# A change to a kernel

A Trainium2 kernel in raw Bass. Each change is traced through the code before it is run; then its result is given, and at the end why.

## The inputs

From the reference program:

~~~python
D_MODEL = 1024
BATCH = 1
SEQ = 256
DEPTH = 2
HEAD_DIM = 64
N_MIX_HEADS = D_MODEL // HEAD_DIM
CONV_WIDTH = D_MODEL // 4
CONV_GROUPS = CONV_WIDTH // HEAD_DIM
RET_HEADS = (N_MIX_HEADS - CONV_GROUPS) // 2
MOBA_HEADS = N_MIX_HEADS - CONV_GROUPS - RET_HEADS
RET_WIDTH = RET_HEADS * HEAD_DIM
MOBA_WIDTH = MOBA_HEADS * HEAD_DIM
IN_COLS = 4 * RET_WIDTH + 3 * MOBA_WIDTH + 3 * CONV_WIDTH
CONV_K = 3
RET_CHUNK = 128
MOBA_BLOCK = 256
MOBA_TOPK = 3
MOBA_Q_CHUNK = 16
REL_BUCKETS = 32
REL_MAX_DIST = 128
ROPE_BASE = 10000.0
D_FF = 256 * ((8 * D_MODEL // 3 + 255) // 256)
DN_ALPHA = (2.0 * DEPTH) ** 0.25
DN_BETA = (8.0 * DEPTH) ** -0.25
LN_EPS = 1e-5
F32 = jnp.float32
CTX_LEN = 256
GRID_W = 64
N_Q_HEADS = 8
N_KV_HEADS = 2
GQA_GROUP = N_Q_HEADS // N_KV_HEADS
Q_WIDTH = N_Q_HEADS * HEAD_DIM
KV_WIDTH = N_KV_HEADS * HEAD_DIM
CONV_WIDTH_2 = D_MODEL - Q_WIDTH
CONV_KERNEL = 31
IN_COLS_2 = Q_WIDTH + 2 * KV_WIDTH + 2 * CONV_WIDTH_2
Q_BLOCK = 128
def setup_inputs(seed=0):
    out = dict(first_inputs(seed))
    for name, value in second_inputs(seed + 1).items():
        if name != "x":
            out[name + "_2"] = value
    return out
def setup_inputs(seed=0):
    import zlib
    import numpy as np
    out = dict(_drawn_inputs(seed))
    spreads = {}
    factors = {'rel_bias': 3.522,
     'q_gain_2': 8.0,
     'k_gain_2': 8.0,
     'conv_b_2': 3.861,
     'ln_g_2': 4.602,
     'ln_b_2': 5.14,
     'beta_attn_2': 5.265,
     'beta_conv_2': 5.383,
     'final_g_2': 2.825}
    for name, (base, spread) in spreads.items():
        noise = np.random.default_rng([zlib.crc32(name.encode()), seed]).standard_normal(out[name].shape)
        drawn = base * np.exp(spread * noise) if base else spread * noise
        out[name] = __import__('jax').numpy.asarray(drawn.astype(out[name].dtype))
    for name, factor in factors.items():
        out[name] = (out[name] * factor).astype(out[name].dtype)
    return out
~~~

## The kernel

This version passes the check below. Parts that the changes do not touch are left out, as marked.

~~~python
from contextlib import ExitStack
import concourse.bass as bass
import numpy as np
from concourse import mybir
F32 = mybir.dt.float32
I32 = mybir.dt.int32
U32 = mybir.dt.uint32
ALU = mybir.AluOpType
ACT = mybir.ActivationFunctionType
AX = mybir.AxisListType.X
P = 128
D = 1024
# ... lines 13 to 17 left out
RET_H, MOBA_H = 6, 6
# ... lines 19 to 21 left out
FT = FF // P
# ... lines 23 to 32 left out
EH, EK, TOPK = 8, 128, 16
PICKS = EH * TOPK
N_EXP = EK * EK
LOW = -3.0e38
RING = 8
# ... lines 38 to 86 left out
def program(nc, A, out):
    with ExitStack() as ctx:
# ... lines 89 to 97 left out
        row_landed = [sem(f"row_landed{i}") for i in range(RING)]
# ... lines 99 to 134 left out
        catT_ready = sem("catT_ready")
# ... lines 136 to 143 left out
        conv_done = sem("conv_done")
# ... lines 145 to 150 left out
        dots_ready = sem("dots_ready")
        gelu_ready = sem("gelu_ready")
# ... lines 153 to 156 left out
        rel_dram = nc.dram_tensor("rel_dram", (MOBA_H, 2 * S - 1), F32, kind="Internal")
        bias_dram = nc.dram_tensor("bias_dram", (P, MOBA_H * 3 * P), F32, kind="Internal").ap()
# ... lines 159 to 171 left out
        ROWS = sbuf("ROWS", [P, RING, D])
        H = sbuf("H", [P, TT, D])
        ACC = sbuf("ACC", [P, TT, D])
        PROD = sbuf("PROD", [P, D])
        IDX = sbuf("IDX", [P, TT, PICKS], I32)
        IDXS = sbuf("IDXS", [P, 2, RING2], I32)
        WGT = sbuf("WGT", [P, TT, PICKS])
        DOT = sbuf("DOT", [P, TT, PICKS])
# ... lines 180 to 184 left out
        COEF = sbuf("COEF", [P, TT, PICKS])
# ... lines 186 to 223 left out
        BESIDE = (lambda k: ROWS[:, k, :], row_landed, RING)
        ALONE = (lambda k: W[:, k // 4, (k % 4) * D:(k % 4 + 1) * D], row_landed2, RING2)
        def gather_rows(pool, ring, table, src, n0, n=PICKS):
            slot, landed, size = ring
            with pool.Fori(0, n // (2 * size)) as e:
                for half in range(2):
                    pool.wait_ge(rows_used, e * 2 * size + n0 + half * size + 1)
                    nc.gpsimd.tensor_copy(IDXS[:, half, 0:size], src(e * 2 + half)).then_inc(idx_copied, 1)
                    for k in range(size):
                        pool.wait_ge(rows_used, e * 2 * size + n0 + half * size + k + 1)
                        pool.sem_inc(gather_issued, 1)
                        if k == 0:
                            pool.wait_ge(idx_copied, e * 2 + n0 // size + half + 1)
                            pool.sem_inc(gather_issued, 1)
                        nc.gpsimd.indirect_dma_start(
                            slot(k), None, tables[table], bass.IndirectOffsetOnAxis(IDXS[:, half, k:k + 1], 0),
                        ).then_inc(landed[k], 16)
        def dot_step(dve, ring, h, k, n, before):
            slot, landed, size = ring
            dve.wait_ge(landed[k], (n + before) * 16 + 16)
            nc.vector.tensor_tensor_reduce(slot(k), slot(k), h, 1.0, 0.0, ALU.mult, ALU.add,
                                           DOTS[:, k:k + 1]).then_inc(rows_used, 1)
        def dots_out(dve, ring, dots, n, link):
            size = ring[2]
            dve.wait_ge(rows_used, n * size + 2 * size)
            link(nc.vector.tensor_copy(dots, DOTS[:, 0:size]))
        def dot_round(dve, ring, h, dots, n, before, link):
            for k in range(ring[2]):
                dot_step(dve, ring, h, k, n, before)
            dots_out(dve, ring, dots, n, link)
        def sum_round(dve, ring, acc, coef, n, before):
            slot, landed, size = ring
            for k in range(size):
                dve.wait_ge(landed[k], (n + before) * 16 + 16)
                dve.wait_ge(rows_used, n * size + size + k)
                nc.vector.scalar_tensor_tensor(acc, slot(k), coef(k), acc, ALU.mult, ALU.add).then_inc(rows_used, 1)
# ... lines 260 to 296 left out
        with ExitStack() as ph:
            SCR = sbuf("SCR", [16, P], at=ph)
            SCS = sbuf("SCS", [16, P], at=ph)
            REL = sbuf("REL", [REL_BUCKETS + 1, MOBA_H], at=ph)
            BUCK = sbuf("BUCK", [REL_BUCKETS + 1, 2 * S - 1], at=ph)
            RELT = sbuf("RELT", [MOBA_H, 2 * S - 1], at=ph)
            HANK = sbuf("HANK", [P, MOBA_H, 3 * P], at=ph)
            BIAS = sbuf("BIASS", [P, MOBA_H, 3 * P], at=ph)
            with nc.Block() as block:
                groups = Groups()
                @block.tensor
                def _(pe):
# ... lines 309 to 317 left out
                    nc.tensor.matmul(PS[0:MOBA_H, b, 0:2 * S - 1], REL[:], BUCK[:], start=True,
# ... lines 319 to 322 left out
                    for h in range(MOBA_H):
# ... lines 324 to 338 left out
                def _(act):
# ... lines 340 to 342 left out
                    nc.scalar.copy(RELT[:], PS[0:MOBA_H, 1, 0:2 * S - 1]).then_inc(act_step, 1)
# ... lines 344 to 346 left out
                    for h in range(MOBA_H):
                        for first, n, o in ((P, P, 0), (0, 2 * P, P)):
                            src = bass.AP(rel_dram, h * (2 * S - 1) + first, [[1, P], [1, n]])
                            act.dma_start(HANK[:, h, o:o + n], src).then_inc(late_rows_loaded, 16)
                    mod_act(act, groups, 0)
                    for h in range(MOBA_H):
                        act.wait_ge(groups_done, groups.of("bias", h))
                        nc.scalar.copy(BIAS[:, h, :], PS[:, groups.at["bias", h, "bank"], 0:3 * P]).then_inc(score_read, 1)
                    act.wait_ge(score_read, MOBA_H)
# ... lines 356 to 371 left out
        def stream_buffers(ph, latent):
# ... lines 373 to 375 left out
            B["T1"] = PROD[:, 0:TT * 320].rearrange("p (t n) -> p t n", t=TT)
# ... lines 377 to 404 left out
            B["J"] = sbuf("J", [P, 2, PICKS], U32, at=ph)
            B["JF"] = sbuf("JF", [P, 2, PICKS], at=ph)
            B["EI"] = sbuf("EI", [P, 2 + TT, PICKS], at=ph)
# ... lines 408 to 414 left out
        def stream_pe(pe, groups, B, latent):
# ... lines 416 to 500 left out
            transposes(pe, banks, groups, "yT", lambda t, k: B["Y"][:, t, k * P:(k + 1) * P], 4, catT_ready, 0)
            pe.wait_ge(catT_ready, 2)
            for half in range(2):
# ... lines 504 to 514 left out
                if half == 0:
                    pe.wait_ge(merged_ready, 2)
                    transposes(pe, banks, groups, "oT", lambda t, k: B["O"][:, t, k * P:(k + 1) * P], 4, catT_ready, 2)
                    pe.wait_ge(catT_ready, 4)
# ... lines 519 to 583 left out
        def stream_act(act, groups, B, l, latent):
# ... lines 585 to 644 left out
            for name, k0, beta in (("yT", 4, TAPS2 + 2), ("oT", 0, TAPS2 + 1)):
                for j in range(2):
# ... lines 647 to 650 left out
                    ins.then_inc(catT_ready, 1)
# ... lines 652 to 679 left out
        def stream_dve(dve, link, groups, B, SRC, l, latent):
# ... lines 681 to 691 left out
            def sum_squares(src, width, n=TT):
                i = cur["stat"] % 2
                for t in range(n):
                    ins = nc.vector.tensor_tensor_reduce(PROD[:, 0:width], src(t), src(t), 1.0, 0.0, ALU.mult,
# ... lines 696 to 748 left out
            if latent:
                for h in range(KVH):
                    nc.vector.tensor_copy(B["KT"][:, h, 0:S], KTC[:].rearrange("p l h s -> p (l h) s")[:, bass.ds(l * KVH + h, 1), :].rearrange("p o s -> p (o s)"))
                link(nc.vector.tensor_copy(B["V"][:, 0:TT, :], VC[:].rearrange("p l t n -> p l (t n)")[:, bass.ds(l, 1), :].rearrange("p o n -> p (o n)").rearrange("p (t n) -> p t n", t=TT)))
            dve.sem_inc(rot_ready, 1)
# ... lines 754 to 915 left out
        with ExitStack() as ph:
            PROJ = sbuf("PROJ1", [P, TT, QKV1], at=ph)
            DEC = sbuf("DEC", [P, RET_H, 3 * P], at=ph)
            BIAS = sbuf("BIAS", [P, MOBA_H, 3 * P], at=ph)
            PP = sbuf("PP", [P, 4 * 3 * P], at=ph)
            CF = sbuf("CF", [P, 6 * S], at=ph)
# ... lines 922 to 925 left out
            NM = sbuf("NM1", [P, 2 * MOBA_H], at=ph)
            SUM = sbuf("SUM1", [P, 2, 2 * MOBA_H], at=ph)
# ... lines 928 to 941 left out
            APAD = CF[:, 0:4 * (S + 2)].rearrange("p (i j s) -> p i j s", i=2, j=2)
            HC = PP[:, 0:1024].rearrange("p (i j s) -> p i j s", i=2, j=2)
            HG = [PP[:, 1024:1536].rearrange("p (j s) -> p j s", j=2), PROJ[:, 0, 2048:2560].rearrange("p (j s) -> p j s", j=2)]
            PAIRS = FT // 2
# ... lines 946 to 949 left out
            V_ROUNDS = PICKS // RING
            with nc.Fori(0, L) as l:
                with nc.Block() as block:
                    groups = Groups()
                    taken = {}
                    @block.tensor
                    def _(pe):
# ... lines 957 to 985 left out
                        for h in range(RET_H + 1):
                            if h < RET_H:
# ... lines 988 to 1003 left out
                        for i in range(MOBA_H + 2):
                            if i < MOBA_H:
# ... lines 1006 to 1011 left out
                            if 1 <= i <= MOBA_H:
# ... lines 1013 to 1030 left out
                        transposes(pe, banks, groups, "yT", lambda t, k: YR[:, t, k * P:(k + 1) * P], 3, catT_ready, 0)
                        pe.wait_ge(merged_ready, 2)
                        transposes(pe, banks, groups, "oT", lambda t, k: YM[:, t, k * P:(k + 1) * P], 3, catT_ready, 2)
                        pe.wait_ge(catT_ready, 4)
# ... lines 1035 to 1076 left out
                        with pe.Fori(0, (PAIRS - 3) // 2) as it:
# ... lines 1078 to 1080 left out
                        taken["per"] = groups.n - at_loop
                        groups.n += taken["per"] * ((PAIRS - 3) // 2 - 1)
                        up(PAIRS - 1, 0, 0)
                        down(PAIRS - 2, 1, 0)
                        down(PAIRS - 1, 0, 0, last=True)
                    @block.sync
                    def _(sp):
# ... lines 1088 to 1094 left out
                            load(c)
                        sp.dma_start(DEC[:].rearrange("p h n -> p (h n)"), A["decay"]).then_inc(consts_loaded, 16)
                        sp.dma_start(BIAS[:].rearrange("p h n -> p (h n)"), bias_dram).then_inc(consts_loaded, 16)
                        for c in range(4, 10):
                            sp.wait_ge(groups_done, groups.of(*last[c - 4]))
                            load(c)
                        up_v = A["w_up"].rearrange("l (k p) (h f n) -> l f h p k n", p=P, h=2, n=2 * P)[l]
                        down_v = A["w_down"].rearrange("l (f j p) n -> l f p j n", p=P, j=2)[l]
                        def load_up(i, r):
                            for half in range(2):
                                sp.dma_start(wslot(r, DK, 512)[:, :, half * 2 * P:(half + 1) * 2 * P], up_v[i, half]
                                             ).then_inc(up_loaded[r], 16)
                        def load_down(i, r):
                            sp.dma_start(wslot(2 + r, 2, D), down_v[i]).then_inc(down_loaded[r], 16)
                        sp.wait_ge(groups_done, groups.of("u", 3))
                        load_down(0, 0)
                        sp.wait_ge(groups_done, groups.of("u", 5))
                        load_down(1, 1)
                        sp.wait_ge(groups_done, groups.of("ms", MOBA_H - 1))
                        for i, name in enumerate(("ln1_g", "ln1_b")):
                            sp.dma_start(PROJ[:, i, 0:D], A[name].rearrange("(o l) n -> l o n", o=1)[l].to_broadcast([P, D])
                                         ).then_inc(late_rows_loaded, 16)
                        sp.wait_ge(groups_done, groups.of("mix", 0, 1))
                        load_up(0, 0)
                        sp.wait_ge(groups_done, groups.of("mix", 1, 1))
                        load_up(1, 1)
                        for i, name in enumerate(("ln2_g", "ln2_b")):
                            sp.dma_start(PROJ[:, i, D:2 * D], A[name].rearrange("(o l) n -> l o n", o=1)[l].to_broadcast([P, D])
                                         ).then_inc(rows_loaded, 16)
                        per = taken["per"]
                        sp.wait_ge(groups_done, groups.of("up", 0, 1))
                        load_up(2, 0)
                        sp.wait_ge(groups_done, groups.of("down", 0))
                        load_down(2, 0)
                        with sp.Fori(0, (PAIRS - 3) // 2) as it:
                            sp.wait_ge(groups_done, it * per + groups.of("up", 1, 1))
                            load_up(it * 2 + 3, 1)
                            sp.wait_ge(groups_done, it * per + groups.of("down", 1))
                            load_down(it * 2 + 3, 1)
                            sp.wait_ge(groups_done, it * per + groups.of("up", 2, 1))
                            load_up(it * 2 + 4, 0)
                            sp.wait_ge(groups_done, it * per + groups.of("down", 2))
                            load_down(it * 2 + 4, 0)
                        sp.wait_ge(rows_used, RING + 2 * PICKS)
                        sp.dma_start(cs_dram[l], PROD[:]).then_inc(stored, 16)
                        sp.wait_ge(stored, 16)
                    @block.scalar
                    def _(act):
                        def bank(*name):
                            act.wait_ge(groups_done, groups.of(*name))
                            return groups.at[name + ("bank",)]
                        for j in range(DK // 2):
                            b = bank("xT", j)
                            nc.scalar.copy(XT[:, 2 * j:2 * j + 2, :].rearrange("p k s -> p (k s)"), PS[:, b, :]).then_inc(xT_ready, 1)
                        for c, (o, n) in enumerate(PROJ_CH):
                            for t in range(TT):
                                b = bank("proj", c, t)
                                nc.scalar.copy(PROJ[:, t, o:o + n], PS[:, b, 0:n]).then_inc(proj_ready, 1)
                        for j in range(6):
                            b = bank("u", j)
                            nc.scalar.copy(CONV[:, j, :], PS[:, b, 0:S]).then_inc(conv_in_ready, 1)
                        act.wait_ge(proj_ready, TT * NPC)
                        nc.scalar.activation(PROJ[:, :, RG:RG + RW], PROJ[:, :, RG:RG + RW], ACT.Silu).then_inc(silu_ready, 1)
                        act.wait_ge(rot_ready, 1)
                        for j in range(3):
                            b = bank("mqk", j)
                            nc.scalar.copy(MT(2 * j), PS[:, b, 0:S])
                            nc.scalar.copy(MT(2 * j + 1), PS[:, b, S:2 * S]).then_inc(qkT_ready, 1)
                        for j in range(3):
                            b = bank("rqk", j)
                            nc.scalar.copy(RT[:, 2 * j:2 * j + 2, :].rearrange("p k s -> p (k s)"), PS[:, b, :]).then_inc(qkT_ready, 1)
                        root(act, TT * RET_H, 0, 1.0 / HD, 0)
                        for i in range(MOBA_H):
                            act.wait_ge(max_ready, i + 1)
                            nc.scalar.activation(PR[:, i % 2, 0:P], PR[:, i % 2, 0:P], ACT.Exp, bias=NM[:, 2 * i:2 * i + 1],
                                                 accum_out=SUM[:, 0, i:i + 1])
                            nc.scalar.activation(PR[:, i % 2, P:3 * P], PR[:, i % 2, P:3 * P], ACT.Exp, bias=NM[:, 2 * i + 1:2 * i + 2],
                                                 accum_out=SUM[:, 0, MOBA_H + i:MOBA_H + i + 1]).then_inc(probs_ready, 1)
                        for name, k0 in (("yT", 0), ("oT", 3)):
                            for j in range(2):
# ... lines 1175 to 1186 stand in the diff
                            if i >= 2:
                                act.wait_ge(conv_done, i + lap)
                            nc.scalar.copy(APAD[:, r, :, 2:2 + S], PS[:, 2 * r, :].rearrange("p (j s) -> p j s", j=2)).then_inc(up_read, 1)
                            act.wait_ge(conv_done, i + 2 + lap)
                            nc.scalar.activation(HC[:, r], HC[:, r], ACT.Gelu).then_inc(gelu_done, 1)
                        act.wait_ge(conv_done, 1)
                        hidden(0, 0, 0, 0)
                        hidden(1, 1, 0, 0)
                        with act.Fori(0, (PAIRS - 3) // 2) as it:
                            hidden(2, 0, it * 2, it * per)
                            hidden(3, 1, it * 2, it * per)
                        hidden(PAIRS - 1, 0, 0, 0)
                        root(act, TT, 2, 1.0, 0)
                    @block.vector
                    def _(dve):
                        link = dve_chain(dve)
                        dve.sem_inc(rows_used, RING)
                        link(nc.vector.tensor_copy(PROD[:], H[:].rearrange("p t d -> p (t d)")[:, bass.ts(l, D)]))
                        link(nc.vector.tensor_copy(COEF[:, 1, :], WGT[:].rearrange("p t d -> p (t d)")[:, bass.ts(l, PICKS)]))
                        nc.vector.tensor_scalar(ALPHAI[:], ident, ALPHA, None, ALU.mult)
                        link(nc.vector.memset(GP[:, :, 0:2], 0.0))
# ... lines 1208 to 1214 stand in the diff
                        link.count.leave(EARLY)
                        taken["dots"] = EARLY * RING
                        def dots(n):
                            for _ in range(n):
                                e, k = divmod(taken["dots"], RING)
                                dot_step(dve, BESIDE, PROD[:], k, e, before)
                                if k == RING - 1:
                                    dots_out(dve, BESIDE, DOT[:, 0, e * RING:(e + 1) * RING], e, link)
                                taken["dots"] += 1
                        dve.wait_ge(proj_ready, TT * NPC)
                        cos, sin = (angles(c).to_broadcast([P, TT, 12, 32]) for c in (C_COS1, C_SIN1))
                        qk = PROJ[:, :, 0:2 * RW].rearrange("p t (h d) -> p t h d", h=12)
                        qr = QROT.rearrange("p t (h d) -> p t h d", h=12)
                        for half, (f1, f2, op) in enumerate(((cos, sin, ALU.subtract), (sin, cos, ALU.add))):
                            nc.vector.tensor_tensor(T1, qk[:, :, :, 0:32], f1, ALU.mult)
                            link(nc.vector.tensor_tensor(T2, qk[:, :, :, 32:64], f2, ALU.mult))
                            ins = nc.vector.tensor_tensor(qr[:, :, :, half * 32:half * 32 + 32], T1, T2, op)
                            if half == 0:
                                link(ins)
                        ins.then_inc(rot_ready, 1)
                        dve.wait_ge(conv_in_ready, 6)
                        dve.wait_ge(rot_ready, 1)
                        link(nc.vector.tensor_tensor(GP[:, :, 2:2 + S], CONV[:, 2:4, :], CONV[:, 4:6, :], ALU.mult))
                        for k in range(3):
                            for j in range(2):
                                tap = COLS[:, 3 * FT + 2 * k + j:3 * FT + 2 * k + j + 1]
                                if k == 0:
                                    ins = nc.vector.tensor_scalar(CT[:, 6 + j, :], GP[:, j, 0:S], tap, None, ALU.mult)
                                else:
                                    ins = nc.vector.scalar_tensor_tensor(CT[:, 6 + j, :], GP[:, j, k:k + S], tap, CT[:, 6 + j, :], ALU.mult, ALU.add)
                            link(ins)
                        nc.vector.tensor_tensor(CT[:, 6:8, :], CT[:, 6:8, :], CONV[:, 0:2, :], ALU.mult).then_inc(conv_ready, 1)
                        dve.wait_ge(consts_loaded, 32)
                        for h in range(RET_H):
                            dve.wait_ge(groups_done, groups.of("rs", h))
                            if h >= 2:
# ... lines 1251 to 1257 stand in the diff
                        def spread(ap):
                            return ap.rearrange("p (t h o) -> p t h o", t=TT, o=1).to_broadcast([P, TT, RET_H, HD])
                        raw = PS[:, 4:6, 0:RW].rearrange("p t (h d) -> p t h d", h=RET_H)
                        yr = YR.rearrange("p t (h d) -> p t h d", h=RET_H)
                        link(nc.vector.tensor_reduce(NM[:, 0:12].rearrange("p (t h) -> p t h", t=TT), raw, AX, ALU.add))
                        link(nc.vector.tensor_scalar(NM[:, 0:12], NM[:, 0:12], 1.0 / HD, None, ALU.mult))
                        link(nc.vector.tensor_tensor(yr, raw, spread(NM[:, 0:12]), ALU.subtract))
                        link(nc.vector.tensor_tensor(SQ, YR, YR, ALU.mult))
                        nc.vector.tensor_reduce(st[:, 0, 0:12].rearrange("p (t h) -> p t h", t=TT),
                                                SQ.rearrange("p t (h d) -> p t h d", h=RET_H), AX, ALU.add).then_inc(stat_ready, 1)
                        def scores(i):
                            dve.wait_ge(groups_done, groups.of("ms", i))
                            if i >= 2:
                                dve.wait_ge(groups_done, groups.of("pT", i - 2))
                            ins = nc.vector.scalar_tensor_tensor(PR[:, i % 2, :], PS[:, groups.at["ms", i, "bank"], 0:3 * P], HD ** -0.5,
                                                                 BIAS[:, i, :], ALU.mult, ALU.add)
                            ins.then_inc(act_in_ready, 1)
                            dve.wait_ge(act_in_ready, i + 1)
                            nc.vector.tensor_reduce(NM[:, 2 * i:2 * i + 1], PR[:, i % 2, 0:P], AX, ALU.max, negate=True)
                            nc.vector.tensor_reduce(NM[:, 2 * i + 1:2 * i + 2], PR[:, i % 2, P:3 * P], AX, ALU.max, negate=True
                                                    ).then_inc(max_ready, 1)
                        scores(0)
                        dve.wait_ge(root_ready, 1)
                        link(nc.vector.reciprocal(ri[:, 0, 0:12], rt[:, 0, 0:12]))
                        link(nc.vector.tensor_tensor(yr, yr, spread(ri[:, 0, 0:12]), ALU.mult))
                        dve.wait_ge(silu_ready, 1)
                        nc.vector.tensor_tensor(YR, YR, PROJ[:, :, RG:RG + RW], ALU.mult).then_inc(merged_ready, 1)
                        for i in range(MOBA_H):
                            if i + 1 < MOBA_H:
                                scores(i + 1)
                            dve.wait_ge(groups_done, groups.of("pT", i))
# ... lines 1289 to 1302 stand in the diff
                                cols = slice(c * 512, (c + 1) * 512)
                                nc.vector.scalar_tensor_tensor(X[:, t, cols], X[:, t, cols], ALPHA, PS[:, groups.at["mix", c, t, "bank"], :],
                                                               ALU.mult, ALU.add).then_inc(mix_read, 1)
                        dve.wait_ge(mix_read, 4)
                        def norm(halves, i, rows):
                            for t in range(TT):
                                nc.vector.bn_stats(BN[:, t, 0:6], halves(t, 0))
                                link(nc.vector.bn_stats(BN[:, t, 6:12], halves(t, 1)))
                                link(nc.vector.bn_aggr(BN[:, t, 12:14], BN[:, t, 0:12]))
                            nc.vector.tensor_copy(st[:, i % 2, 0:TT], BN[:, :, 13]).then_inc(stat_ready, 1)
                            dve.wait_ge(root_ready, i + 1)
                            link(nc.vector.reciprocal(ri[:, i % 2, 0:TT], rt[:, i % 2, 0:TT]))
                            for t in range(TT):
                                for n in range(2):
                                    ins = nc.vector.tensor_scalar(X[:, t, n * 512:(n + 1) * 512], halves(t, n), BN[:, t, 12:13],
                                                                  ri[:, i % 2, t:t + 1], ALU.subtract, ALU.mult)
                            link(ins)
                            link(nc.vector.tensor_tensor(X[:], X[:], PROJ[:, 0:1, rows:rows + D].to_broadcast([P, TT, D]), ALU.mult))
# ... lines 1321 to 1332 stand in the diff
                                for j in range(2):
                                    c = k * FT + j
                                    tap = COLS[:, 2 * i + c:2 * i + c + 1] if pair is None else COLS[:, bass.ds(pair * 2 + c, 1)]
                                    if k == 0:
                                        ins = nc.vector.tensor_scalar(HC[:, r, j, :], APAD[:, r, j, 0:S], tap, None, ALU.mult)
                                    else:
                                        ins = nc.vector.scalar_tensor_tensor(HC[:, r, j, :], APAD[:, r, j, k:k + S], tap, HC[:, r, j, :], ALU.mult, ALU.add)
                                if k < 2:
# ... lines 1341 to 1349 stand in the diff
                                down_before = groups.of("down", 0) if i == 2 else groups.of("down", 1)
                                if i == PAIRS - 1:
                                    down_before = groups.of("down", 2) + per * ((PAIRS - 3) // 2 - 1)
# ... lines 1353 to 1366 stand in the diff
                    @block.gpsimd
                    def _(pool):
                        idx = IDX[:].rearrange("p t n -> p (t n)")
                        for i, table in enumerate(("peer_u_2", "peer_v_2")):
                            gather_rows(pool, BESIDE, table, lambda e: idx[:, bass.ds(l * PICKS + e * RING, RING)], i * PICKS)
                phase_end()
        AR = ROWS[:].rearrange("p k d -> p (k d)")
        KX = AR[:, 0:2 * D].rearrange("p (t d) -> p t d", t=TT)
        KS = AR[:, 2 * D:4 * D].rearrange("p (t d) -> p t d", t=TT)
        KGATE = AR[:, 4 * D:5 * D]
        KVS = AR[:, 5 * D:5 * D + TT * 2 * KVW].rearrange("p (t n) -> p t n", t=TT)
        KD = AR[:, 6 * D:6 * D + TT * 2 * KVW].rearrange("p (t h c d) -> p t h c d", t=TT, h=KVH, c=2)
        KW = CT
        def keys_pe(pe, banks, groups, B):
            pe.wait_ge(keys_loaded, 16 * 6)
            b = banks.take(cols_ready, 2)
            nc.tensor.transpose(PS[:, b, 0:16], B["MODR"][:], ident[0:16, 0:16]).then_inc(groups_done, groups.mark("kcols"))
            groups.at["kcols", "bank"] = b
            pe.wait_ge(norm_ready, 2 * TT)
            transposes(pe, banks, groups, "kxT", lambda t, k: KS[:, t, k * P:(k + 1) * P], DK, xT_ready, 8)
            pe.wait_ge(xT_ready, 12)
            for t in range(TT):
                b = banks.take(proj_ready, 4 + t + 1)
                matmul_rows(pe, b, (0, 2 * KVW), lambda k: XT[:, k, t * P:(t + 1) * P], lambda k: KW[:, k, :], DK).then_inc(
                    groups_done, groups.mark("kproj", t))
                groups.at["kproj", t, "bank"] = b
            pe.wait_ge(rot_ready, 2)
            transposes(pe, banks, groups, "kT", lambda t, k: KD[:, t, k].rearrange("p c d -> p (c d)"), KVH, qkT_ready, 3)
        def keys_sp(sp, B):
            sp.wait_ge(picks_ready, 2 * TT)
            for dst, src in ((KX, cx_dram.rearrange("p (t d) -> p t d", t=TT)), (KS, cs_dram.rearrange("t p d -> p t d")),
                             (KGATE, mod_dram[0, 1:2, 5 * D:6 * D].to_broadcast([P, D])),
                             (B["GAIN"][:, 1, :], A["k_gain_2"][1:2, :].to_broadcast([P, HD])),
                             (B["MODR"][:], mod_dram[1, 1:2, 0:2 * D].rearrange("o (k p) -> (o k) p", p=P)),
                             (KW[:], wview("w_in_2", 1)[:, :, QW:QKV2])):
                sp.dma_start(dst, src).then_inc(keys_loaded, 16)
        def keys_act(act, groups, B):
            root(act, TT, 7, 1.0 / D, 1)
            act.wait_ge(cols_ready, 2)
            for j in range(DK // 2):
                act.wait_ge(groups_done, groups.of("kxT", j))
                for k in range(2):
                    ins = nc.scalar.activation(XT[:, 2 * j + k, :], PS[:, groups.at["kxT", j, "bank"], k * S:(k + 1) * S], ACT.Identity,
                                               bias=B["MODC"][:, 2 * j + k:2 * j + k + 1], scale=B["MODC"][:, 8 + 2 * j + k:9 + 2 * j + k])
                ins.then_inc(xT_ready, 1)
            for t in range(TT):
                act.wait_ge(groups_done, groups.of("kproj", t))
                nc.scalar.copy(KVS[:, t, :], PS[:, groups.at["kproj", t, "bank"], 0:2 * KVW]).then_inc(proj_ready, 1)
            root(act, TT * KVH, 8, 1.0 / HD, 1)
            act.wait_ge(groups_done, groups.of("kT", 0))
            nc.scalar.copy(KTC[:, 1], PS[:, groups.at["kT", 0, "bank"], :].rearrange("p (k s) -> p k s", k=KVH)).then_inc(qkT_ready, 1)
        def keys_dve(dve, link, groups, B, statistic, inverse, step):
            k4 = KVS[:, :, 0:KVW].rearrange("p t (h d) -> p t h d", h=KVH)
            if step == 0:
                dve.wait_ge(keys_loaded, 16 * 6)
                link(nc.vector.tensor_tensor(KS, KS, KGATE.rearrange("p (o d) -> p o d", o=1).to_broadcast([P, TT, D]), ALU.mult))
                link(nc.vector.tensor_tensor(KX, KX, KS, ALU.add))
                for t in range(TT):
                    ins = nc.vector.tensor_tensor_reduce(PROD[:], KX[:, t, :], KX[:, t, :], 1.0, 0.0, ALU.mult, ALU.add, st[:, 1, t:t + 1])
                    if t == 0:
                        link(ins)
                statistic(ins)
            elif step == 1:
                r = inverse(7, TT)
                for t in range(TT):
                    nc.vector.tensor_scalar(KS[:, t, :], KX[:, t, :], r[:, t:t + 1], None, ALU.mult).then_inc(norm_ready, 1)
                dve.wait_ge(groups_done, groups.of("kcols"))
                b = groups.at["kcols", "bank"]
                nc.vector.tensor_copy(B["MODC"][:, 0:8], PS[:, b, 0:8])
                nc.vector.tensor_scalar(B["MODC"][:, 8:16], PS[:, b, 8:16], 1.0, None, ALU.add).then_inc(cols_ready, 1)
            elif step == 2:
                dve.wait_ge(proj_ready, 4 + TT)
                nc.vector.tensor_copy(VC[:, 1], KVS[:, :, KVW:2 * KVW])
                sq = PROD[:, 0:TT * KVW].rearrange("p (t h d) -> p t h d", t=TT, h=KVH)
                link(nc.vector.tensor_tensor(sq, k4, k4, ALU.mult))
                statistic(nc.vector.tensor_reduce(st[:, 0, 0:4].rearrange("p (t h) -> p t h", t=TT), sq, AX, ALU.add))
            else:
                r = inverse(8, TT * KVH)
                link(nc.vector.tensor_tensor(k4, k4, r[:, 0:4].rearrange("p (t h o) -> p t h o", t=TT, o=1).to_broadcast([P, TT, KVH, HD]), ALU.mult))
                for c in range(2):
                    ins = nc.vector.tensor_tensor(KD[:, :, :, c, :], k4, B["GAIN"][:, 1:2, :].rearrange("p (t o) d -> p t o d", t=1).to_broadcast([P, TT, KVH, HD]), ALU.mult)
                ins.then_inc(rot_ready, 1)
        with ExitStack() as ph:
            B = stream_buffers(ph, True)
            for l in range(L):
                with nc.Block() as block:
# ... lines 1453 to 1466 left out
                    def _(act):
                        stream_act(act, groups, B, l, True)
                        for t in range(TT):
# ... lines 1470 to 1472 left out
                            act.wait_ge(dots_ready, t + 1)
                            nc.scalar.activation(DOT[:, t, :], DOT[:, t, :], ACT.Gelu).then_inc(gelu_ready, 1)
                    @block.vector
                    def _(dve):
                        link = dve_chain(dve)
                        search_keys, search_pairs, softmax_tail, statistic, inverse = stream_dve(dve, link, groups, B, X, l, True)
                        dve.sem_inc(rows_used, RING2)
                        rounds = PICKS // RING2
                        before = l * 2 * TT * rounds
# ... lines 1482 to 1485 left out
                        def dot_rounds(t, first, n):
                            with dve.Fori(first, first + n) as e:
                                link.count.enter(e - first, 1)
                                dot_round(dve, ALONE, H[:, t, :], DOT[:, t, bass.ts(e, RING2)], e + 2 * t * rounds, before, link)
                            link.count.leave(n)
                        def sum_rounds(t, first, n):
                            with dve.Fori(first, first + n) as e:
                                sum_round(dve, ALONE, ACC[:, t, :], lambda k: COEF[:, t, bass.ds(e * RING2 + k, 1)], e + (2 * t + 1) * rounds, before)
                        def coefficients(t):
                            dve.sem_inc(dots_ready, 1)
                            softmax_tail(t)
                            dve.wait_ge(gelu_ready, t + 1)
                            link(nc.vector.tensor_tensor(COEF[:, t, :], DOT[:, t, :], WGT[:, t, :], ALU.mult))
                        def onto_stream(t):
                            dve.wait_ge(rows_used, RING2 + 2 * (t + 1) * PICKS)
# ... lines 1501 to 1526 left out
                    def _(pool):
                        stream_pool(pool, groups, B)
                        pool.wait_ge(groups_done, groups.of("pq", TT - 1, 1))
                        half = PICKS // 2
                        for t in range(TT):
                            for i in range(2):
                                pool.wait_ge(picks_ready, 2 * t + i + 1)
                                gather_rows(pool, ALONE, "peer_u_2", lambda e: IDX[:, t, bass.ds(e * RING2 + i * half, RING2)],
                                            2 * t * PICKS + i * half, half)
                            gather_rows(pool, ALONE, "peer_v_2", lambda e: IDX[:, t, bass.ds(e * RING2, RING2)], (2 * t + 1) * PICKS)
# ... lines 1537 to 1562 left out
def constants():
# ... lines 1564 to 1588 left out
    decay = np.zeros((P, RET_H, 3 * P), np.float32)
    for h in range(RET_H):
# ... lines 1591 to 1595 left out
    return {"consts": c, "buckets": buckets, "decay": decay.reshape(P, RET_H * 3 * P)}
# ... lines 1597 to 1614 left out
~~~

## The check

Each version is built for the chip and then run in the instruction-level simulator with its race detector on. The run must end, and the outputs must be finite and agree with the reference within bounds. A version can fail by a data race, a semaphore race, a deadlock, NaN or inf, wrong values, a read of memory that it has not written, or a refusal by the build. The simulator fills memory that was never written with NaN and refuses most reads of bytes that still belong to an earlier tile.

## Change 1, to the kernel above

~~~diff
--- before.py
+++ after.py
@@ -1175,12 +1175,12 @@
                                 b = bank(name, j)
                                 n = 2 - j
                                 nc.scalar.copy(CT[:, k0 + 2 * j:k0 + 2 * j + n, :].rearrange("p k s -> p (k s)"), PS[:, b, 0:n * S]).then_inc(catT_ready, 1)
-                        act.wait_ge(dots_ready, 1)
-                        nc.scalar.activation(DOT[:, 0, :], DOT[:, 0, :], ACT.Gelu).then_inc(gelu_ready, 1)
                         root(act, TT, 1, 1.0, 0)
                         for j in range(DK // 2):
                             b = bank("x1T", j)
                             nc.scalar.copy(XT[:, 2 * j:2 * j + 2, :].rearrange("p k s -> p (k s)"), PS[:, b, :]).then_inc(xT_ready, 1)
+                        act.wait_ge(dots_ready, 1)
+                        nc.scalar.activation(DOT[:, 0, :], DOT[:, 0, :], ACT.Gelu).then_inc(gelu_ready, 1)
                         per = taken["per"]
                         def hidden(i, r, lap, glap):
                             act.wait_ge(groups_done, groups.of("up", i, 0) + glap)
@@ -1208,7 +1208,7 @@
                         dve.wait_ge(groups_done, groups.of("cols"))
                         nc.vector.tensor_copy(COLS[:], PS[:, 0, 0:3 * FT + 6]).then_inc(cols_ready, 1)
                         before = l * 2 * V_ROUNDS
-                        EARLY, MID = 6, 6
+                        EARLY, PER_HEAD, LATE = 4, 4, 3
                         with dve.Fori(0, EARLY) as e:
                             link.count.enter(e, 1)
                             dot_round(dve, BESIDE, PROD[:], DOT[:, 0, bass.ts(e, RING)], e, before, link)
@@ -1251,7 +1251,7 @@
                                 dve.wait_ge(groups_done, groups.of("rpv", h - 2))
                             nc.vector.tensor_tensor(PT[:, h % 2, :], PS[:, groups.at["rs", h, "bank"], 0:3 * P], DEC[:, h, :], ALU.mult
                                                     ).then_inc(ret_ready, 1)
-                            dots(MID * RING // 2 // RET_H)
+                            dots(PER_HEAD)
                         dve.wait_ge(groups_done, groups.of("rpv", RET_H - 1))
                         def heads(ap):
                             return ap.rearrange("p t (h d) -> p (t h) d", h=RET_H)
@@ -1289,14 +1289,13 @@
                             if i >= 2:
                                 dve.wait_ge(groups_done, groups.of("pv", i - 2))
                             nc.vector.tensor_copy(PT[:, i % 2, :], PS[:, groups.at["pT", i, "bank"], 0:3 * P]).then_inc(probsT_ready, 1)
-                            dots(MID * RING // 2 // MOBA_H)
+                            dots(PER_HEAD)
                         link(nc.vector.reciprocal(SUM[:, 1, :], SUM[:, 0, :]))
                         dve.wait_ge(groups_done, groups.of("pv", MOBA_H - 1))
                         nc.vector.tensor_tensor(YM.rearrange("p t (h d) -> p t h d", h=MOBA_H),
                                                 PS[:, 6:8, 0:MW].rearrange("p t (h d) -> p t h d", h=MOBA_H),
                                                 spread(SUM[:, 1, :]), ALU.mult).then_inc(merged_ready, 1)
-                        dots(PICKS - taken["dots"])
-                        dve.sem_inc(dots_ready, 1)
+                        dots(LATE * RING)
                         for c in range(2):
                             for t in range(TT):
                                 dve.wait_ge(groups_done, groups.of("mix", c, t))
@@ -1321,12 +1320,18 @@
                             nc.vector.tensor_tensor(X[:], X[:], PROJ[:, 1:2, rows:rows + D].to_broadcast([P, TT, D]), ALU.add).then_inc(h_ready, 1)
                         dve.wait_ge(late_rows_loaded, 32)
                         norm(lambda t, n: X[:, t, n * 512:(n + 1) * 512], 1, 0)
+                        dve.wait_ge(catT_ready, 4)
+                        nc.vector.memset(APAD[:, :, :, 0:2], 0.0).then_inc(conv_done, 1)
+                        dots(PICKS - taken["dots"])
+                        dve.sem_inc(dots_ready, 1)
                         dve.wait_ge(gelu_ready, 1)
                         link(nc.vector.tensor_tensor(COEF[:, 0, :], DOT[:, 0, :], COEF[:, 1, :], ALU.mult))
                         link(nc.vector.memset(PROD[:], 0.0))
-                        dve.wait_ge(catT_ready, 4)
-                        nc.vector.memset(APAD[:, :, :, 0:2], 0.0).then_inc(conv_done, 1)
                         per = taken["per"]
+                        def sum_rows(m):
+                            sum_round(dve, BESIDE, PROD[:], lambda k: COEF[:, 0, m * RING + k:m * RING + k + 1] if isinstance(m, int)
+                                      else COEF[:, 0, bass.ds(m * RING + k, 1)], m + V_ROUNDS, before)
+                        sum_rows(0)
                         def hidden(i, r, pair, lap, glap, rounds, n8):
                             dve.wait_ge(up_read, i + 1 + lap)
                             for k in range(3):
@@ -1341,9 +1346,7 @@
                                     link(ins)
                             ins.then_inc(conv_done, 1)
                             for v in range(rounds):
-                                m = n8 + v
-                                sum_round(dve, BESIDE, PROD[:], lambda k: COEF[:, 0, m * RING + k:m * RING + k + 1] if isinstance(m, int)
-                                          else COEF[:, 0, bass.ds(m * RING + k, 1)], m + V_ROUNDS, before)
+                                sum_rows(n8 + v)
                             dve.wait_ge(gelu_done, i + 1 + lap)
                             dve.wait_ge(groups_done, groups.of("up", i, 1) + glap)
                             if i >= 2:
@@ -1353,14 +1356,15 @@
                                 dve.wait_ge(groups_done, down_before + glap)
                             nc.vector.tensor_tensor(HG[r], HC[:, r], PS[:, 2 * r + 1, :].rearrange("p (j s) -> p j s", j=2), ALU.mult
                                                     ).then_inc(hidden_ready, 1)
-                        hidden(0, 0, None, 0, 0, 1, 0)
+                        hidden(0, 0, None, 0, 0, 0, 1)
                         hidden(1, 1, None, 0, 0, 1, 1)
                         with dve.Fori(0, (PAIRS - 3) // 2) as it:
                             link.count.enter(it, 4)
                             hidden(2, 0, it * 2 + 2, it * 2, it * per, 2, it * 3 + 2)
                             hidden(3, 1, it * 2 + 3, it * 2, it * per, 1, it * 3 + 4)
                         link.count.leave((PAIRS - 3) // 2)
-                        hidden(PAIRS - 1, 0, None, 0, 0, 2, 14)
+                        hidden(PAIRS - 1, 0, None, 0, 0, 1, 14)
+                        sum_rows(V_ROUNDS - 1)
                         dve.wait_ge(groups_done, groups.of("down", PAIRS - 1))
                         dve.wait_ge(rows_loaded, 32)
                         norm(lambda t, n: PS[:, 4 + 2 * t + n, :], 2, D)
~~~

### Trace

1. Hunks in order.
 - Scalar stream: the `dots_ready` wait and the Gelu of `DOT[:, 0, :]` move from before `root(act, TT, 1, ...)` to after the four x1T copies.
 - Vector: `EARLY, MID = 6, 6` becomes `EARLY, PER_HEAD, LATE = 4, 4, 3`, which changes the trips of the first `Fori`.
 - Retention and MOBA head loops: `dots(PER_HEAD)`.
 - After YM: `dots(LATE * RING)`, with no `dots_ready` increment there.
 - After norm 1: the `catT_ready` wait and the APAD memset (`conv_done`) come first, then the remaining dots, `dots_ready`, the `gelu_ready` wait, COEF, the PROD memset, and a new `sum_rows` with `sum_rows(0)`.
 - `hidden` calls `sum_rows(n8 + v)`.
 - Rounds change: hidden 0 has none, the last hidden has one, and `sum_rows(V_ROUNDS - 1)` follows it.

2. Dot counts. PICKS = 8 * 16 = 128, RING = 8, so there are 16 rounds. The early loop covers rounds 0..3, and `taken["dots"]` = 4 * 8 = 32. The old per-head amount was 6 * 8 // 2 // 6 = 4, so PER_HEAD is the same number. Retention gives 32 + 24 = 56 and MOBA gives 80. LATE * RING = 24 gives 104, and `PICKS - taken["dots"]` = 24 gives 128. Rounds 4..15 are each closed by `k == RING - 1`. Four dots are half a round, so head 0 does k 0..3 of round 4 and head 1 does k 4..7, then `dots_out`. Every DOT column is written once.

3. Do the semaphore values still fit? `dve.sem_inc(rows_used, RING)` starts the count at 8, and each dot adds 1. `dots_out` for round n waits for n * 8 + 16: for n = 0 that is 16 = 8 + 8, for n = 9 it is 88 = 8 + 80, and for n = 15 it is 136 = 8 + 128. All are reached by dots already issued. The landing wait `(n + before) * 16 + 16` depends on the round number and the layer only. The early loop has one link per trip, and `link.count.enter(e, 1)` with `leave(EARLY)` still uses that number. `dve_chain` itself is left out.

4. Can the gather side starve? The pool waits for `e * 2 * size + n0 + half * size + k + 1`. Slot k of round 1 needs 8 + k + 1, which dot k of round 0 supplies. Holding dots back until after norm 1 delays refills, but neither the mix nor norm 1 waits on a gathered row. No closed loop arises there.

5. Does the scalar move make a cycle? Scalar order is now catT copies, root 1, x1T copies, `act.wait_ge(dots_ready, 1)`, Gelu. Vector order is mix, norm 1 (`stat_ready`, wait `root_ready` 2, `h_ready`), catT wait, memset, 24 dots, `dots_ready`, wait `gelu_ready`. Root 1 is now ahead of the Gelu, which norm 1 requires, since `dots_ready` comes only after norm 1. The x1T banks need `h_ready`, also raised before the dots. Had the scalar hunk been missing, norm 1 and the Gelu would wait on each other; with it the chain runs forward. The tensor lines of the up and down products are left out; what is printed shows no wait of vector on them before `up_read`.

6. DOT across engines. The final `dots_out` is `link(nc.vector.tensor_copy(dots, DOTS...))`, then `dve.sem_inc(dots_ready, 1)`. That increment is a sequencer one, which by the Trainium skill's PSUM page does not itself mark completion of earlier engine work. The order therefore rests on the link preceding it, as it did for the last old dot round. The call ends at k = 7 of round 15, so nothing unlinked follows that copy. Gelu increments `gelu_ready` on the instruction, and vector waits for 1 before reading DOT for COEF.

7. PROD now has to survive longer. It holds `H` from the top of the block as the dot operand, and is read for rounds 13..15 after norm 1. Do mix or norm 1 write it? Mix writes `X`; norm writes BN, `st`, `ri` and `X`, and reads PROJ. No printed line of this block writes PROD between. The zeroing comes after `dots_out` waited for rows_used 136, so every dot has finished reading. ROWS is touched here only by gathers, dots and sums. `COEF[:, 1, :]` is likewise untouched until its product.

8. APAD memset. It writes columns 0:2 of a view of CF, whose other aliases are left out. Its guard `dve.wait_ge(catT_ready, 4)` moved with it. The `gelu_ready` wait that used to precede it is gone from that place. Did that wait carry anything else? It ordered earlier scalar work, and norm 1 has already passed `root_ready` 2, which sits after the catT copies in the scalar stream; `catT_ready` 4 marks those copies themselves complete. The mix groups were also awaited. Scalar still waits `conv_done` 1 before hidden 0, and vector reads APAD only after `up_read`, so memset and read are ordered across the two engines.

9. Numbers of `conv_done`: memset makes 1, hidden i makes i + 2. Scalar waits i + 2 + lap before Gelu on HC and i + lap before refilling a slot. Unchanged by the moved increment, whose only source is still vector.

10. Sum rounds. FF = 256 * 11 = 2816, FT = 22, PAIRS = 11, so the loop has 4 trips. `sum_rows(0)`, hidden 1 does 1; trip 0 does 2, 3 and 4; trip 2 does 8, 9, 10; trip 3 does 11, 12, 13; the last hidden does 14; then `sum_rows(15)`. All sixteen appear once, in order. Waits: m = 0, k = 0 needs 16 * 8 + 8 = 136, the value after the last dot. Round 1 needs 144, after eight sums. Round 15, k = 7 needs 31 * 8 + 15 = 263, and the final increment gives 264 = `RING + 2 * PICKS`, the value sync awaits before storing PROD.

11. Does `sum_rows(0)` read settled operands? COEF's product and the PROD memset are both linked. Each accumulate then waits for the previous one through rows_used, so the read-after-write on PROD is semaphore ordered, which the Trainium skill's VectorE page requires even on one engine. The scalar operand is `[P, 1]`, integer m takes the slice branch, and expression m takes `bass.ds`. `before` is an ordinary closure name set earlier.

12. Hidden 0 with no rounds. After its taps it waits `gelu_done` 1 and the up group, then multiplies. HC's last writer is scalar's Gelu, marked by `gelu_done`, so no filler work was serving as order. The loop body keeps four links (two per hidden), matching `enter(it, 4)`, and `sum_round` adds none.

13. Tail. `sum_rows(15)` precedes the down wait and norm 2; norm 2 does not touch PROD, so the store sees the final sum.

14. Weighing. No fault follows from the printed lines. The riskiest change is the last dots after norm 1, closed by the scalar order root 1, x1T, then `dots_ready`; the longest-lived data is PROD, whose zeroing follows rows_used 136. Remaining doubt lies in the omitted aliases and the link helper. The forecast is that the version passes.

Verdict before the run: it passes the check (chance of passing: 90 in 100).

### Result

The version passed the check.

## Why change 1 passed

A near version deadlocked:

~~~text
DeadlockException: Deadlock detected!
simulate(): machine quiescent with 19 timeline(s) still parked — deadlock:
  core 0 I-13637: parked on SemWait { wait: SyncWait { sync_type: semaphore, id: 135, ant_name: Some("groups_done"), wait_mode: sem_ge_imm, wait_value: Some(73), wait_reg: None }, receive_overhead_ns: 0 }
  core 0 I-13719: parked on SemWait { wait: SyncWait { sync_type: semaphore, id: 181, ant_name: Some("rows_used"), wait_mode: sem_ge_reg, wait_value: None, wait_reg: Some("Pool_tmp_4574") }, receive_overhead_ns: 8 }
[cut]
~~~

From that version to this one (the hunks that bear on the fault; 5 others are left out):

~~~diff
--- before.py
+++ after.py
@@ -1176,10 +1176,10 @@
                                 n = 2 - j
                                 nc.scalar.copy(CT[:, k0 + 2 * j:k0 + 2 * j + n, :].rearrange("p k s -> p (k s)"), PS[:, b, 0:n * S]).then_inc(catT_ready, 1)
-                        act.wait_ge(dots_ready, 1)
-                        nc.scalar.activation(DOT[:, 0, :], DOT[:, 0, :], ACT.Gelu).then_inc(gelu_ready, 1)
                         root(act, TT, 1, 1.0, 0)
                         for j in range(DK // 2):
                             b = bank("x1T", j)
                             nc.scalar.copy(XT[:, 2 * j:2 * j + 2, :].rearrange("p k s -> p (k s)"), PS[:, b, :]).then_inc(xT_ready, 1)
+                        act.wait_ge(dots_ready, 1)
+                        nc.scalar.activation(DOT[:, 0, :], DOT[:, 0, :], ACT.Gelu).then_inc(gelu_ready, 1)
                         per = taken["per"]
                         def hidden(i, r, lap, glap):
~~~

The easiest place to break is norm 1 on the vector engine. It does `dve.wait_ge(root_ready, i + 1)`, that is `root_ready` 2, which `root(act, TT, 1, 1.0, 0)` on the scalar stream must supply. `dve.sem_inc(dots_ready, 1)` now comes after that norm.

The change keeps this right by placing `act.wait_ge(dots_ready, 1)` and the Gelu after that root and the four `x1T` copies. Scalar serves norm 1 and the copies first, vector then finishes the dots and signals, and scalar runs the Gelu.

The only hunk given as bearing on the fault is scalar's, so the near version, whose vector lines are not printed, already signalled `dots_ready` after norm 1, but scalar still waited for it ahead of the root. Scalar waited for vector's signal and vector waited for scalar's root: a certain cycle in the code, whatever the timing. It does not depend on how many dots are done early, since the signal itself stands behind norm 1.

The message shows only two of 19 parked instructions, a `groups_done` wait for 73 and Pool's `rows_used` wait. They are likely followers: the sum rounds that advance `rows_used` come after the stuck norm. The deciding rule is from the code: an in-order stream must not wait for a signal that needs its own later work.

The trace in hindsight. Step 5 decided it: it set root 1, norm 1, `dots_ready` and the Gelu in order, and said that without the scalar move norm 1 and the Gelu would wait on each other, which is the near version's failure. Recounted, the 128 dots, waits 136, 144 and 263, the final 264 and sums 0 to 15 agree with the code. Steps 3 and 8 rested partly on the left-out `dve_chain` and CF aliases, and step 5 on the left-out body of `root`. The result settles those doubts for the simulator only; a chip is not run.

To carry over. When a signal is moved behind a later wait on one engine, check that the stream receiving it does not wait for it ahead of the work that supplies that later wait.
